# A change to a kernel

A Trainium2 kernel in Tile. Each change is traced through the code before it is run; then its result is given, and at the end why.

## The inputs

From the reference program:

~~~python
D_MODEL = 1024
BATCH = 1
SEQ = 512
DEPTH = 1
DEC_BATCH = 1
DEC_SEQ = 512
PAST_LEN = 128
A_HEADS = 8
A_HEAD_DIM = 64
A_WIDTH = A_HEADS * A_HEAD_DIM
DECAY_LORA = 64
ICLR_LORA = 64
GATE_LORA = 160
GN_EPS = 64e-5
B_HEADS = 8
Q_RANK = 256
KV_RANK = 128
QK_NOPE = 64
QK_ROPE = 32
V_DIM = 64
B_WIDTH = B_HEADS * V_DIM
ROPE_THETA = 10000.0
Q_BLOCK = 128
D_FF = ((8 * D_MODEL // 3 + 255) // 256) * 256
RMS_EPS = 1e-6
SHIFT_WIDTH = 3 * A_WIDTH + 2 * DECAY_LORA + 2 * ICLR_LORA + GATE_LORA
IN_SPLITS = (2 * D_MODEL, SHIFT_WIDTH, Q_RANK, KV_RANK, QK_ROPE)
N_IN = sum(IN_SPLITS)
A_SPLITS = (A_WIDTH, A_WIDTH, A_WIDTH, DECAY_LORA, DECAY_LORA, ICLR_LORA, ICLR_LORA, GATE_LORA)
kernel_name = "hybrid_rwkv7_mla_gated_encoder"
_drawn_inputs = setup_inputs
def setup_inputs(seed: int = 0) -> dict:
    key = jax.random.key(seed)
    ks = jax.random.split(key, 32)
    f32 = jnp.float32
    def nrm(k, shape, scale):
        return jax.random.normal(k, shape, f32) * scale
    return {
        "x_prompt": nrm(ks[0], (BATCH, SEQ, D_MODEL), 1.0),
        "x_sample": nrm(ks[1], (DEC_BATCH, DEC_SEQ, D_MODEL), 1.0),
        "norm_mix_g": 1.0 + nrm(ks[2], (DEPTH, D_MODEL), 0.02),
        "w_in": nrm(ks[3], (DEPTH, D_MODEL, N_IN), D_MODEL ** -0.5),
        "shift_mu": 0.3 + nrm(ks[4], (DEPTH, 2, SHIFT_WIDTH), 0.1),
        "decay_w2": nrm(ks[5], (DEPTH, 2, DECAY_LORA, A_WIDTH), 0.1 * DECAY_LORA ** -0.5),
        "decay_w0": nrm(ks[6], (DEPTH, 2, A_WIDTH), 1.0),
        "iclr_a2": nrm(ks[7], (DEPTH, 2, ICLR_LORA, A_WIDTH), 0.1 * ICLR_LORA ** -0.5),
        "iclr_a0": nrm(ks[8], (DEPTH, 2, A_WIDTH), 0.5),
        "gate_g2": nrm(ks[9], (DEPTH, GATE_LORA, A_WIDTH), GATE_LORA ** -0.5),
        "k_k": 0.85 + nrm(ks[10], (DEPTH, A_WIDTH), 0.05),
        "k_a": 1.0 + nrm(ks[11], (DEPTH, A_WIDTH), 0.05),
        "r_k": nrm(ks[12], (DEPTH, A_HEADS, A_HEAD_DIM), 0.1),
        "gn_g": 1.0 + nrm(ks[13], (DEPTH, A_WIDTH), 0.02),
        "gn_b": nrm(ks[14], (DEPTH, A_WIDTH), 0.02),
        "w_oa": nrm(ks[15], (DEPTH, A_WIDTH, D_MODEL), A_WIDTH ** -0.5),
        "q_norm_g": 1.0 + nrm(ks[16], (DEPTH, Q_RANK), 0.02),
        "w_uq": nrm(ks[17], (DEPTH, Q_RANK, B_HEADS * (QK_NOPE + QK_ROPE)), Q_RANK ** -0.5),
        "kv_norm_g": 1.0 + nrm(ks[18], (DEPTH, KV_RANK), 0.02),
        "w_ukv": nrm(ks[19], (DEPTH, KV_RANK, B_HEADS * (QK_NOPE + V_DIM)), KV_RANK ** -0.5),
        "w_ob": nrm(ks[20], (DEPTH, B_WIDTH, D_MODEL), B_WIDTH ** -0.5),
        "w_out": nrm(ks[21], (DEPTH, D_MODEL, D_MODEL), D_MODEL ** -0.5),
        "norm_ffn_g": 1.0 + nrm(ks[22], (DEPTH, D_MODEL), 0.02),
        "w_gu": nrm(ks[23], (DEPTH, D_MODEL, 2 * D_FF), D_MODEL ** -0.5),
        "w_down": nrm(ks[24], (DEPTH, D_FF, D_MODEL), D_FF ** -0.5),
        "final_norm_g": 1.0 + nrm(ks[25], (D_MODEL,), 0.02),
    }
def setup_inputs(seed=0):
    import zlib
    import numpy as np
    out = dict(_drawn_inputs(seed))
    spreads = {}
    factors = {'norm_mix_g': 4.338,
     'decay_w2': 8.0,
     'iclr_a2': 6.636,
     'k_k': 31.681,
     'gn_g': 119.031,
     'gn_b': 125.605,
     'q_norm_g': 8.0,
     'kv_norm_g': 8.0,
     'norm_ffn_g': 15.726,
     'final_norm_g': 22.095}
    for name, (base, spread) in spreads.items():
        noise = np.random.default_rng([zlib.crc32(name.encode()), seed]).standard_normal(out[name].shape)
        drawn = base * np.exp(spread * noise) if base else spread * noise
        out[name] = __import__('jax').numpy.asarray(drawn.astype(out[name].dtype))
    for name, factor in factors.items():
        out[name] = (out[name] * factor).astype(out[name].dtype)
    return out
~~~

## The kernel

This version passes the check below. Parts that the changes do not touch are left out, as marked.

~~~python
import math
from contextlib import ExitStack
import numpy as np
import concourse.bass as bass
import concourse.tile as tile
from concourse import mybir
from concourse._compat import with_exitstack
F32 = mybir.dt.float32
F32R = mybir.dt.float32r
AF = mybir.ActivationFunctionType
ALU = mybir.AluOpType
AX = mybir.AxisListType
PSUM = bass.MemoryType.PSUM
DRAM = bass.MemoryType.DRAM
P = 128
NB = 2
S = 512
D = 1024
KD = D // P
FF = 2816
NFF = FF // P
CH = 64
NCH = S // CH
NPAIR = 4
KAPPA = math.exp(-0.5)
RMS_EPS = 1e-6
GN_EPS = 64e-5
QSCALE = 96 ** -0.5
C_GMIX, C_GFFN, C_MU0, C_MU1, C_KK, C_KA, C_RK, C_GNG, C_GNB, C_W0, C_A0, C_QG, C_KVG = (
    0, 8, 16, 32, 48, 52, 56, 60, 64, 68, 76, 84, 86)
NCOL = 87
NF = 4
NST = 1
PSTAG = ("mg", 2)
ALAG = 2
NSTART = 27
L1, L2, L3 = 0.8, 0.7, 0.9
TL = 42
SLACK = 1.4
SLS = 1.4
PB = (4, 1)
PCE = lambda nc: nc.gpsimd
PRE = lambda nc: nc.vector
QLE = lambda nc: nc.vector
NT = 2
NBLK = 6
GD = 2
TCARGS = dict(schedule_with_timeline_sim=True)
LSPLIT = lambda nc: ((nc.gpsimd, 0, 16),)
T_W, T_A, T_G, T_X, T_R, T_K, T_V = 0, 1, 2, 3, 4, 8, 12
@with_exitstack
def trunk(ctx, tc, outs, x, w_in, w2, g2, w_uq, w_ukk, w_ukv, w_oab, w_out, w_gu, w_down,
# ... lines 53 to 55 left out
    def pool(stack, name, bufs=1, **kw):
        return stack.enter_context(tc.tile_pool(name=name, bufs=bufs, reuse_waits="tile", **kw))
    def ppool(stack, name, bufs=1):
        return stack.enter_context(tc.tile_pool(name=name, bufs=bufs, space=PSUM, reuse_waits="tile"))
    pe = {"cost": 0.0, "now": 0.0, "pin": False}
    def pin(ins, cost):
        if pe["pin"]:
            tc.keep_in_program_order(ins)
        pe["cost"] += cost
    def mm(out, lhsT, rhs, start=True, stop=True, **kw):
        n = math.prod(rhs.shape[1:]) * (1 if rhs.dtype == F32R else 4) / 2400
        pin(nc.tensor.matmul(out, lhsT, rhs, start=start, stop=stop, **kw), n if out.shape[0] > 64 else n / 2)
    def tr4(ps, src):
        for t in range(4):
            pin(nc.tensor.transpose(ps[:, t * P:(t + 1) * P], src(t), idn), P / 1200)
    def split(hi, lo, src, eng=None):
        nc.scalar.copy(hi, src)
        (eng or nc.vector).tensor_sub(lo, src, hi)
    def mm3(out, whi, wlo, xhi, xlo, start=True, stop=True, **kw):
        mm(out, whi, xhi, start=start, stop=False, **kw)
        yield 0
        mm(out, whi, xlo, start=False, stop=False, **kw)
        yield 0
        mm(out, wlo, xhi, start=False, stop=stop, **kw)
        yield 0
    const = pool(ctx, "const")
    dram = pool(ctx, "dram", space=DRAM)
    col = const.tile([P, NCOL], F32, name="col")
    nc.sync.dma_start(col, cols)
    idn = const.tile([P, P], F32, name="idn")
    nc.sync.dma_start(idn, ident)
    def cc(i, n=1, rows=slice(0, P)):
        return col[rows, i:i + n]
    c0 = const.tile([P, 16], F32, name="c0")
    half = const.tile([P, 16], F32, name="half")
    oka = const.tile([P, 4], F32, name="oka")
# ... lines 92 to 95 left out
    ones = const.tile([P, 1], F32, name="ones")
    nc.gpsimd.memset(ones, 1.0)
    mhalf = const.tile([P, 16], F32, name="mhalf")
    nc.gpsimd.memset(mhalf, -0.5)
    rwkv_in = [[dram.tile([P, 8, S], F32, name=f"rwkv_in{b}{p}") for p in range(NPAIR)] for b in range(NB)]
    gate_d = [[dram.tile([P, 2, S], F32, name=f"gate_d{b}{j}") for j in range(KD)] for b in range(NB)]
    o_d = [[dram.tile([P, S], F32, name=f"o_d{b}{p}") for p in range(NPAIR)] for b in range(NB)]
    y_d = [[dram.tile([P, S], F32, name=f"y_d{b}{p}") for p in range(NPAIR)] for b in range(NB)]
    def rstd_cols(dst, ss, n, scale, eps):
        nc.vector.tensor_scalar(dst, ss, scale, eps, op0=ALU.mult, op1=ALU.add)
        nc.gpsimd.tensor_tensor(dst, dst, mhalf[:, :n], op=ALU.pow)
    def row_stats(pp, sq, nh, name):
        ps = pp.tile([P, 512], F32, tag="mg", name=f"ss_{name}")
        sel = blk2sb if nh == 2 else ones
        for t in range(4):
            mm(ps[:, t * nh:(t + 1) * nh], sq[:, t * P:(t + 1) * P], sel)
        return ps[:, :4 * nh]
    def bcast_rows(sp, pp, rn, nh, name, rbtag):
        rb = sp.tile([P, S], F32, tag=rbtag[0], bufs=rbtag[1], name=f"rb_{name}")
        rb = rb.rearrange("p (t h c) -> p t h c", t=4, h=nh)
        nc.scalar.copy(rb, rn.rearrange("p (t h) -> p t h", t=4).unsqueeze(3).to_broadcast([P, 4, nh, P // nh]))
        ps = pp.tile([P, 512], F32, tag="mg", name=f"rbp_{name}")
        tr4(ps, lambda t: rb[:, t].rearrange("p h c -> p (h c)"))
        return ps
# ... lines 120 to 148 left out
    msk = cp.tile([P, P], F32, name="msk")
    nc.sync.dma_start(msk, mask2)
    rst = cp.tile([P, S], F32, name="rst")
    nc.sync.dma_start(rst, reset)
    b64 = cp.tile([P, P], F32, name="b64")
    nc.sync.dma_start(b64, blk64)
    blk2sb = cp.tile([P, 2], F32, name="blk2sb")
# ... lines 156 to 158 left out
    def pf(name):
        return psf.tile([P, S], F32, tag="f", bufs=NF, name=name)
    def mg(name):
        return psf.tile([P, S], F32, tag="mg", bufs=2, name=name)
    class _MG:
        def tile(self, shape, dt, tag=None, name=None):
            return mg(name)
    class _PS:
        def tile(self, shape, dt, tag=None, name=None):
            return psf.tile([P, S], F32, tag=PSTAG[0], bufs=PSTAG[1], name=name)
    class _PF:
        def tile(self, shape, dt, tag=None, name=None):
            return pf(name)
    e_d = [dram.tile([32, CH, CH], F32, name=f"e_d{i}") for i in range(2)]
    nt_d = [dram.tile([32, CH, CH], F32, name=f"nt_d{i}") for i in range(2)]
    bo_d = [[dram.tile([P, S], F32, name=f"bo_d{b}{p}") for p in range(NPAIR)] for b in range(NB)]
    mla_d = [dram.tile([P, 3, S], F32, name=f"mla_d{b}") for b in range(NB)]
    kr_d = [dram.tile([64, S], F32, name=f"kr_d{b}") for b in range(NB)]
# ... lines 177 to 180 left out
    h_hi = [hp.tile([P, KD, S], F32R, name=f"h_hi{b}") for b in range(NB)]
    h_lo = [hp.tile([P, KD, S], F32R, name=f"h_lo{b}") for b in range(NB)]
    wp = pool(hst, "w1", side="right")
    def norm_T(t, xt, sp, newps, gcol, hi, lo, name):
        ss = sp.tile([P, 1], F32, tag="nss", bufs=4, name=f"nss_{name}{t}")
        ht = sp.tile([P, D], F32, tag="nh", bufs=2, name=f"nh_{name}{t}")
# ... lines 187 to 189 left out
        ts = slice(t * P, (t + 1) * P)
        for g in range(2):
# ... lines 192 to 194 left out
            sc = sp.tile([P, 4, P], F32, tag="nsc", bufs=2, name=f"nsc_{name}{t}{g}")
# ... lines 196 to 199 left out
    def proj(ti, name):
        res = [pf(f"pj_{name}{b}") for b in range(NB)]
        wt = []
        for q in range(2):
            raw = wp.tile([P, 4 * P], F32, tag="wraw", bufs=2, name=f"wraw_{name}{q}")
            nc.sync.dma_start(raw, w_in[ti][:, q * 512:(q + 1) * 512])
            hi = wp.tile([P, 4 * P], F32R, tag="whi", bufs=2, name=f"whi_{name}{q}")
            lo = wp.tile([P, 4 * P], F32R, tag="wlo", bufs=2, name=f"wlo_{name}{q}")
# ... lines 208 to 216 left out
    def sh(name):
        return wp.tile([P, S], F32, tag="sh", bufs=2, name=name)
    def shifted(out, ps, ti, rows=slice(0, P)):
        nc.scalar.activation(out[rows], ps[rows], AF.Copy, scale=c0[rows, ti:ti + 1])
        nc.vector.scalar_tensor_tensor(out=out[rows, 1:S], in0=ps[rows, 0:S - 1], scalar=cc(C_MU0 + ti, 1, rows),
                                       in1=out[rows, 1:S], op0=ALU.mult, op1=ALU.add)
        nc.vector.scalar_tensor_tensor(out=out[rows, 0:S - 1], in0=ps[rows, 1:S], scalar=cc(C_MU1 + ti, 1, rows),
                                       in1=out[rows, 0:S - 1], op0=ALU.mult, op1=ALU.add)
    def rkv_tiles(p):
        for i, ti in enumerate((T_R, T_K, T_V)):
            for b, ps in enumerate((yield from proj(7 + 3 * p + i, f"rkv{p}{i}"))):
                t = sh(f"shr{p}{i}{b}")
                shifted(t, ps, ti + p)
                nc.sync.dma_start(rwkv_in[b][p][:, i], t)
    def gate_tile(j, e):
        for b, ps in enumerate((yield from proj(19 + 2 * j + e, f"gt{j}{e}"))):
            t = sh(f"gtt{j}{e}{b}")
            nc.scalar.activation(t, ps, AF.Tanh, scale=0.5)
            nc.sync.dma_start(gate_d[b][j][:, e], t)
    def mla_tiles():
        for i in range(3):
            for b, ps in enumerate((yield from proj(i, f"mla{i}"))):
                t = sh(f"mla{i}{b}")
                nc.scalar.copy(t, ps)
                nc.sync.dma_start(mla_d[b][:, i], t)
    with ExitStack() as s0:
        xp = pool(s0, "xp")
        xts = []
        for b in range(NB):
            xt = []
            for t in range(4):
                xtile = xp.tile([P, D], F32, tag="x", bufs=8, name=f"x{b}{t}")
# ... lines 249 to 254 left out
    def lora_phase():
        with ExitStack() as sl:
            lp = pool(sl, "lora")
            lw = [[lp.tile([P, S], F32R, name=f"lw{b}{i}") for i in range(2)] for b in range(NB)]
            la = [[lp.tile([P, S], F32R, name=f"la{b}{i}") for i in range(2)] for b in range(NB)]
            lg = [[lp.tile([P, S], F32R, name=f"lg{b}{i}") for i in range(2)] for b in range(NB)]
            lx = [[lp.tile([P, S], F32R, name=f"lx{b}{i}") for i in range(2)] for b in range(NB)]
            tosb = lp.tile([64, S], F32, name="tosb")
# ... lines 263 to 292 left out
            w2hi = lp.tile([P, 4, S], F32R, name="w2hi")
            w2lo = lp.tile([P, 4, S], F32R, name="w2lo")
            g2hi = lp.tile([P, 2, S], F32R, name="g2hi")
            g2lo = lp.tile([P, 2, S], F32R, name="g2lo")
            for i in range(4):
                t = lp.tile([P, S], F32, tag="raw", bufs=2, name=f"w2raw{i}")
                nc.sync.dma_start(t, w2[i])
                split(w2hi[:, i], w2lo[:, i], t)
            for i in range(2):
                t = lp.tile([P, S], F32, tag="raw", bufs=2, name=f"g2raw{i}")
                nc.sync.dma_start(t, g2[i])
                split(g2hi[:, i], g2lo[:, i], t)
            for p in range(NPAIR):
                for b in range(NB):
                    sl_p = slice(p * P, (p + 1) * P)
                    for i in range(4):
# ... lines 309 to 311 left out
                        t = lp.tile([P, S], F32, tag="lut", bufs=4, name=f"lut{b}{p}{i}")
# ... lines 313 to 321 left out
                    t = lp.tile([P, S], F32, tag="lut", bufs=4, name=f"lugt{b}{p}")
# ... lines 323 to 327 left out
    def attn_norms(ap, b):
        def nsq(nm):
            return ap.tile([P, S], F32, tag="nsq", bufs=1, name=nm)
        def normed(i0, n, gcol, dsts, nm):
            pq = ap.tile([P, n, S], F32, tag="pq", name=f"pq{nm}")
            nc.sync.dma_start(pq, mla_d[b][:, i0:i0 + n])
            rn = ap.tile([P, 8], F32, tag="rn", bufs=2, name=f"rn{nm}")
            for i in range(n):
                sq = nsq(f"sq{nm}{i}")
                nc.scalar.activation(sq, pq[:, i], AF.Square)
                yield 10 if i == 0 else 1.5
                ps = pf(f"ss_{nm}{i}")
                for t in range(4):
                    mm(ps[:, t:t + 1], sq[:, t * P:(t + 1) * P], ones)
                nc.scalar.copy(rn[:, i * 4:i * 4 + 4], ps[:, :4])
            if n == 2:
                nc.vector.tensor_add(rn[:, :4], rn[:, :4], rn[:, 4:])
            rstd_cols(rn[:, :4], rn[:, :4], 4, 1.0 / (n * P), RMS_EPS)
            yield 4
            rb = bcast_rows(ap, _PF(), rn[:, :4], 1, nm, ("qf", 1))
            for i in range(n):
                t = nsq(f"nf{nm}{i}")
                nc.vector.scalar_tensor_tensor(out=t, in0=pq[:, i], scalar=cc(gcol + i), in1=rb,
                                               op0=ALU.mult, op1=ALU.mult)
                split(*dsts[i], t)
            yield 1
        qn = [[ap.tile([P, S], F32R, tag=f"qn{i}{j}", name=f"qn{b}{i}{j}") for j in range(2)] for i in range(2)]
        yield from normed(0, 2, C_QG, qn, f"q{b}")
        kvn = [ap.tile([P, S], F32R, tag=f"kvn{j}", name=f"kvn{b}{j}") for j in range(2)]
        yield from normed(2, 1, C_KVG, [kvn], f"k{b}")
        return qn, kvn
    def attn_v(ap, b, kvn):
        wv = ap.tile([P, S], F32, tag="pr", bufs=ALAG + 1, name=f"wv{b}")
        nc.sync.dma_start(wv, w_ukv)
        wvh = ap.tile([P, S], F32R, tag="qh", bufs=2, name=f"wvh{b}")
        wvl = ap.tile([P, S], F32R, tag="ql", bufs=2, name=f"wvl{b}")
        split(wvh, wvl, wv)
        vt = ap.tile([P, 4, S], F32, tag="vt", name=f"vt{b}")
# ... lines 366 to 371 left out
        kr = ap.tile([64, S], F32, tag="pr", bufs=ALAG + 1, name=f"kr{b}")
        nc.sync.dma_start(kr, kr_d[b])
        kt = [[ap.tile([P, S], F32R, tag=f"kt{e}{j}", name=f"kt{b}{e}{j}") for j in range(2)] for e in range(2)]
# ... lines 375 to 379 left out
    def attn_k(ap, b, p, kvn):
        wk = ap.tile([P, P], F32, tag="wk", bufs=2, name=f"wk{b}{p}")
        nc.sync.dma_start(wk, w_ukk[p])
        wkh = ap.tile([P, P], F32R, tag="wkh", bufs=2, name=f"wkh{b}{p}")
        wkl = ap.tile([P, P], F32R, tag="wkl", bufs=2, name=f"wkl{b}{p}")
        split(wkh, wkl, wk)
        ps = pf(f"kps{b}{p}")
        yield from mm3(ps, wkh, wkl, kvn[0], kvn[1])
        return ps
    def attn_kt(kt, ps):
        for e in range(2):
            rows = slice(0, 64) if e == 0 else slice(64, 128)
            nc.scalar.copy(kt[e][0][rows], ps[rows])
            nc.vector.tensor_sub(kt[e][1][rows], ps[rows], kt[e][0][rows])
    def attn_q(ap, b, hd, qn, tab):
        wq = ap.tile([P, 2 * P], F32, tag="wq", bufs=2, name=f"wq{b}{hd}")
        nc.sync.dma_start(wq, w_uq[hd])
        wqh = ap.tile([P, 2 * P], F32R, tag="wqh", bufs=2, name=f"wqh{b}{hd}")
        wql = ap.tile([P, 2 * P], F32R, tag="wql", bufs=2, name=f"wql{b}{hd}")
        split(wqh, wql, wq, QLE(nc))
        ps = pf(f"qps{b}{hd}")
# ... lines 401 to 403 left out
        qf = ap.tile([P, S], F32, tag="qf", bufs=1, name=f"qf{b}{hd}")
        nc.vector.tensor_mul(qf, ps, tab[hd % 2])
        qh = ap.tile([P, S], F32R, tag="qh", bufs=2, name=f"qh{b}{hd}")
        ql = ap.tile([P, S], F32R, tag="ql", bufs=2, name=f"ql{b}{hd}")
        split(qh, ql, qf, QLE(nc))
        return qh, ql, pe["now"] + pe["cost"] + 2.6
    def attention(ap, tab):
        pending = []
        def finish():
# ... lines 413 to 428 left out
            ob = ap.tile([P, S], F32, tag="pr", bufs=ALAG + 1, name=f"ob{b}{p}")
# ... lines 430 to 432 left out
        for b in range(NB):
# ... lines 434 to 438 left out
            for hd in range(8):
                qh, ql, at = q
                e = hd % 2
                if e == 0:
                    pT = [ap.tile([P, 4, S], F32, tag="pT", bufs=2, name=f"pT{b}{hd + i}") for i in range(2)]
                for qb in range(4):
# ... lines 445 to 448 left out
                    mx = ap.tile([P, 4], F32, tag="mx", bufs=4, name=f"mx{b}{hd}{qb}")
                    nc.vector.reduce_max(mx[:, 0:1], sc, axis=AX.X)
                    nc.vector.tensor_scalar_mul(mx[:, 1:2], mx[:, 0:1], -QSCALE)
                    pr = ap.tile([P, S], F32, tag="pr", bufs=ALAG + 1, name=f"pr{b}{hd}{qb}")
# ... lines 453 to 477 left out
    zf = rp.tile([P, S], F32, tag="tmp", bufs=NT, name="zf")
    nc.gpsimd.memset(zf, 0.0)
    zr = rp.tile([P, P], mybir.dt.bfloat16, tag="zr", name="zr")
# ... lines 481 to 484 left out
    NI = 2
    HA, HB = slice(0, 64), slice(64, 128)
    Q = [slice(i * 32, i * 32 + 32) for i in range(4)]
    def tr_halves(name, src, dsts):
        ps = mg(name)
        tr4(ps, lambda t: src[:, t * P:(t + 1) * P])
        for dst, h in dsts:
            d2 = dst.rearrange("p (t o) k -> p o t k", o=2)
            for o in range(2):
                nc.scalar.copy(d2[:, o], ps[o * 64:(o + 1) * 64].rearrange("p (t c) -> p t c", t=4)[:, :, h * 64:(h + 1) * 64])
    class Unit:
        count = 0
        def __init__(self, b, p):
            self.b, self.p, self.nm = b, p, f"{b}{p}"
            self.par = Unit.count % 2
            Unit.count += 1
        def tmp(self, name):
            return rp.tile([P, S], F32, tag="tmp", bufs=NT, name=f"{name}{self.nm}")
        def prep(self, free):
            b, p, nm, tmp = self.b, self.p, self.nm, self.tmp
            kra, krb, arb, bka, bkb = [], [], [], [], []
            x3 = rp.tile([P, 3, S], F32, tag="rkv", bufs=1, name=f"rkv{nm}")
# ... lines 507 to 515 left out
            rn = rp.tile([P, 8], F32, tag="rn", bufs=2, name=f"rn{nm}")
# ... lines 517 to 520 left out
            nkk = rp.tile([P, S], F32, tag="nkk", bufs=1, name=f"nkk{nm}")
# ... lines 522 to 530 left out
            for d in range(NI):
                def rev(t):
                    return t[:, ::-1] if d else t
                c_ = tmp(f"c{d}")
                nc.sync.dma_start(c_, rwkv_in[b][p][:, 3 + d])
                a_ = rp.tile([P, S], F32, tag="a", bufs=1, name=f"a{nm}{d}")
                nc.sync.dma_start(a_, rwkv_in[b][p][:, 5 + d])
                nc.vector.tensor_tensor_scan(c_, rst, c_, 0.0, op0=ALU.mult, op1=ALU.add)
                pp_ = rp.tile([P, NCH, CH + 1], F32, tag="pp", bufs=2, name=f"pp{nm}{d}")
# ... lines 540 to 542 left out
                bt_ = rp.tile([P, S], F32, tag="bt", bufs=2, name=f"bt{nm}{d}")
                nc.vector.scalar_tensor_tensor(out=bt_, in0=rev(nkk), scalar=-1.0, in1=a_, op0=ALU.mult, op1=ALU.mult)
                nc.vector.tensor_mul(bt_, bt_, c_)
                kt_ = rp.tile([P, S], F32, tag="kt", bufs=2, name=f"kt{nm}{d}")
# ... lines 547 to 551 left out
            sva = rp.tile([P, NI, NCH, CH], F32, tag="sva", bufs=2, name=f"sva{nm}")
            svb = rp.tile([P, NI, NCH, CH], F32, tag="svb", bufs=2, name=f"svb{nm}")
            pc = rp.tile([P, NI, NCH], F32, tag="pc", bufs=2, name=f"pc{nm}")
# ... lines 555 to 557 left out
            for d, (rev, pp_, bt_, kt_) in enumerate(halves):
                ka_ = rp.tile([P, NCH, P], F32, tag="kra", bufs=4, name=f"kra{nm}{d}")
                kb_ = rp.tile([P, NCH, P], F32, tag="krb", bufs=4, name=f"krb{nm}{d}")
# ... lines 561 to 565 left out
                nt_ = rp.tile([P, NCH, CH], F32, tag="nt", bufs=1, name=f"nt{nm}{d}")
                rb_ = rp.tile([P, NCH, CH], F32, tag="arb", bufs=4, name=f"arb{nm}{d}")
# ... lines 568 to 584 left out
            for d, (rev, pp_, bt_, kt_) in enumerate(halves):
# ... lines 586 to 597 left out
                ba_ = rp.tile([P, NCH, CH], F32, tag="bka", bufs=4, name=f"bka{nm}{d}")
                bb_ = rp.tile([P, NCH, CH], F32, tag="bkb", bufs=4, name=f"bkb{nm}{d}")
# ... lines 600 to 616 left out
        def lanes(self):
            nm = self.nm
            nt, ed = nt_d[self.par], e_d[self.par]
            lane = rp.tile([P, 32, 32], F32, tag="lane", bufs=1, name=f"lane{nm}")
# ... lines 621 to 625 left out
            for eng, m0, m1 in LSPLIT(nc):
                el = rp.tile([P, m1 - m0, 32], F32, tag=f"el{m0}", bufs=1, name=f"el{nm}{m0}")
# ... lines 628 to 632 left out
            for s in range(31):
                n = 31 - s
                for eng, m0, m1, el in els:
# ... lines 636 to 638 left out
                    lt = rp.tile([P, 144], F32, tag=f"lt{m0}", bufs=1, name=f"lt{nm}{s}{m0}")
# ... lines 640 to 651 left out
        def merge(self):
# ... lines 653 to 655 left out
            for i in range(NI):
                e_ = rp.tile([P, NCH, CH], F32, tag="e", bufs=4, name=f"e{nm}{i}")
                def tmp3(name):
                    return rp.tile([P, NCH, 32], F32, tag=name, bufs=1, name=f"{name}{nm}{i}")
# ... lines 660 to 681 left out
        def state(self):
            nm, sva, svb, pc, ee = self.nm, self.sva, self.svb, self.pc, self.ee
            kra, krb, arb, bka, bkb = self.kra, self.krb, self.arb, self.bka, self.bkb
            op = psf.tile([P, S], F32, tag="o", bufs=1, name=f"o{nm}")
# ... lines 686 to 688 left out
            for c in range(NCH):
                s1 = psf.tile([P, NI, CH], F32, tag="st", bufs=NST, name=f"s1{nm}{c}")
# ... lines 691 to 693 left out
                rs_ = rp.tile([P, NI, CH], F32, tag="rs", bufs=3, name=f"rs{nm}{c}")
                nc.vector.tensor_copy(rs_, s1)
                def oslice(i):
                    cn = c if i == 0 else NCH - 1 - c
                    return slice(cn * CH, (cn + 1) * CH)
                def orev(i, t):
                    return t if i == 0 else t[:, ::-1]
# ... lines 701 to 707 left out
                if not last:
                    sp_ = rp.tile([P, NI, CH], F32, tag="rs", bufs=3, name=f"sp{nm}{c}")
# ... lines 710 to 712 left out
                s2 = psf.tile([P, NI, CH], F32, tag="st", bufs=NST, name=f"s2{nm}{c}")
# ... lines 714 to 719 left out
                if not last:
                    s3 = psf.tile([P, NI, CH], F32, tag="st", bufs=NST, name=f"s3{nm}{c}")
# ... lines 722 to 732 left out
        def post(self):
            b, p, nm = self.b, self.p, self.nm
            def tmp(name):
                return rp.tile([P, S], F32, tag="pt", bufs=1, name=f"{name}{nm}")
            os_ = rp.tile([P, S], F32, tag="os", bufs=1, name=f"os{nm}")
            nc.scalar.copy(os_, self.op)
            yield 1
            mp = psf.tile([P, S], F32, tag=PSTAG[0], bufs=PSTAG[1], name=f"mp{nm}")
# ... lines 741 to 747 left out
            rn = rp.tile([P, 8], F32, tag="rnp", bufs=2, name=f"gnr{nm}")
# ... lines 749 to 755 left out
    NU = len(units)
    def has(*k):
        return lambda: k in done
    def state_thread():
        for i in range(NU):
            yield has("merge", i)
            yield has("prep", i)
            yield 1
            yield from units[i].state()
            done.add(("state", i))
    def post_thread():
        for i in range(NU):
            yield has("state", i)
            yield from units[i].post()
            done.add(("post", i))
    def prep_thread():
        for i, (_, p) in enumerate(order):
            yield has("rkv", p)
            yield from units[i].prep(has("state", i - 2) if i > 1 else 0)
            done.add(("prep", i))
    def merge_thread():
        for i in range(NU):
            yield has("lanes", units[i].nm)
            yield "at", solved[units[i].nm]
            yield from units[i].merge()
            done.add(("merge", i))
    def fill_thread():
# ... lines 783 to 785 left out
        yield from mla_tiles()
        for j in range(KD):
            for e in range(2):
                yield from gate_tile(j, e)
        hst.close()
        with ExitStack() as sa:
            ap = pool(sa, "attn", side="right")
            tab = []
            for e, src in enumerate((te, to)):
                t = ap.tile([P, S], F32, name=f"tab{e}")
                nc.sync.dma_start(t, src)
                tab.append(t)
            yield from attention(ap, tab)
        mtiles(sw, 1, side="right")
        wop.append(pool(sw, "wo", side="right"))
        wq.append(wo_quarter(0, 0))
    def combine(b, cp_, newps, m):
        yo = [[cp_.tile([P, NPAIR, S], F32R, name=f"yo{b}{e}{j}") for j in range(2)] for e in range(2)]
        for e in (1, 0):
            for p in range(NPAIR):
                t = cp_.tile([P, S], F32, tag="ld", bufs=2, name=f"ld{b}{e}{p}")
                nc.sync.dma_start(t, (y_d, o_d)[e][b][p])
                if e == 0:
                    bg = cp_.tile([P, 2, S], F32, tag="g3", bufs=2, name=f"bg{b}{p}")
                    nc.sync.dma_start(bg[:, 0], bo_d[b][p])
                    nc.sync.dma_start(bg[:, 1], rwkv_in[b][p][:, 7])
                    nc.gpsimd.tensor_add(t, t, bg[:, 0])
                    nc.vector.tensor_mul(t, t, bg[:, 1])
                split(yo[e][0][:, p], yo[e][1][:, p], t)
        yield 8
        for j in range(KD):
            g_ = cp_.tile([P, 2, S], F32, tag="g3", bufs=2, name=f"g3{j}{b}")
            nc.sync.dma_start(g_, gate_d[b][j])
            for e in (1, 0):
                raw = cp_.tile([P, 4 * P], F32, tag="raw", bufs=2, name=f"wab{b}{j}{e}")
                nc.sync.dma_start(raw, w_oab[j][:, e * 512:(e + 1) * 512])
                wt = [cp_.tile([P, 4 * P], F32R, tag=f"w{i}", bufs=2, name=f"wab{b}{j}{e}{i}") for i in range(2)]
                split(*wt, raw)
                ps = newps(f"pab{j}{b}{e}")
                for k in range(NPAIR):
                    ws = slice(k * P, (k + 1) * P)
                    yield from mm3(ps, wt[0][:, ws], wt[1][:, ws], yo[e][0][:, k], yo[e][1][:, k],
                                   start=(k == 0), stop=(k == NPAIR - 1))
                nc.vector.scalar_tensor_tensor(out=g_[:, e], in0=g_[:, e], scalar=1.0, in1=ps,
                                               op0=ALU.add, op1=ALU.mult)
            nc.gpsimd.tensor_add(g_[:, 0], g_[:, 0], g_[:, 1])
            nc.scalar.activation(m[0][:, j], g_[:, 0], AF.Copy, scale=0.5)
            nc.vector.scalar_tensor_tensor(out=m[1][:, j], in0=g_[:, 0], scalar=0.5, in1=m[0][:, j],
                                           op0=ALU.mult, op1=ALU.subtract)
    p4 = ctx.enter_context(ExitStack())
    x2 = []
    mt = [None, None]
    m0st = ExitStack()
    def mtiles(st, b, **kw):
        mp_ = pool(st, f"m{b}", **kw)
        mt[b] = [mp_.tile([P, KD, S], F32R, name=f"m{b}{j}") for j in range(2)]
    sw = ExitStack()
    wop, wq = [], []
    def wo_quarter(b, q):
        hi = wop[0].tile([P, KD, 256], F32R, tag="woh", bufs=2, name=f"woh{b}{q}")
        lo = wop[0].tile([P, KD, 256], F32R, tag="wol", bufs=2, name=f"wol{b}{q}")
        for k2 in range(KD // 2):
            ks = slice(k2 * 2, k2 * 2 + 2)
            raw = wop[0].tile([P, 2, 256], F32, tag="raw", bufs=2, name=f"wor{b}{q}{k2}")
            nc.sync.dma_start(raw, w_out[ks, :, q * 256:(q + 1) * 256].rearrange("k p c -> p k c"))
            split(hi[:, ks], lo[:, ks], raw)
        return hi, lo
    def combine_thread():
        for i in range(NU):
            yield has("post", i)
        yield has("attn", 0)
        rst_.close()
        x2p = pool(p4, "x2p")
        x2.extend(x2p.tile([P, D], F32, name=f"x2_{t}") for t in range(8))
        for t in range(8):
            nc.sync.dma_start(x2[t], x[t // 4, (t % 4) * P:(t % 4 + 1) * P, :])
        mtiles(m0st, 0)
        with ExitStack() as s3:
            yield from combine(0, pool(s3, "c30"), mg, mt[0])
    done.add(("rkv", 0))
    drive([(200000, state_thread()), (150000, post_thread()), (120000, merge_thread()),
           (100000, prep_thread()), (0, fill_thread()), (0, combine_thread())])
    front.close()
    ps4 = ppool(p4, "ps4")
    BANKS = ("b0", "b1", "b2", "b3")
    rot = [0]
    def dn(name):
        rot[0] += 1
        return ps4.tile([P, 512], F32, tag=BANKS[rot[0] % 4], bufs=2, name=name)
    def run(gen):
        for _ in gen:
            pass
    def mm3x(*a, **kw):
        run(mm3(*a, **kw))
    def project(b, qs=range(4)):
        for q in qs:
            wh, wl = wq.pop() if wq else wo_quarter(b, q)
            for t in range(4):
                ts = slice(t * P, (t + 1) * P)
                ps = dn(f"pwo{b}{t}{q}")[:, 0:256]
                for k in range(KD):
                    mm3x(ps, mt[b][0][:, k, ts], mt[b][1][:, k, ts], wh[:, k], wl[:, k],
                         start=(k == 0), stop=(k == KD - 1))
                xv = x2[b * 4 + t][:, q * 256:(q + 1) * 256]
                nc.vector.tensor_add(xv, xv, ps)
    project(0)
    m0st.close()
    with ExitStack() as s3:
        run(combine(1, pool(s3, "c31", side="right"), dn, mt[1]))
        wq.append(wo_quarter(1, 0))
    KH = KD // 2
    def operand(pl, name):
        return [pl.tile([P, KH, S], F32R, name=f"{name}{i}") for i in range(2)]
    b1p = pool(p4, "b1p")
    B11, B21 = operand(b1p, "B11"), operand(b1p, "B21")
    fw = pool(p4, "fw")
    nst = ExitStack()
    np_ = pool(nst, "np4")
    def normed(b, t):
        xt, name = x2[b * 4 + t], f"{b}{t}"
        ss = np_.tile([P, 1], F32, tag="nss", bufs=4, name=f"nssf{name}")
        ht = np_.tile([P, D], F32, tag="nh", bufs=1, name=f"nhf{name}")
        nc.scalar.activation(ht, xt, AF.Square, accum_out=ss)
        rstd_cols(ss, ss, 1, 1.0 / D, RMS_EPS)
        nc.vector.tensor_scalar_mul(ht, xt, ss)
        res = []
        for g in range(2):
            ps = dn(f"nt_f{name}{g}")
            tr4(ps, lambda i: ht[:, (g * 4 + i) * P:(g * 4 + i + 1) * P])
            sc = np_.tile([P, KH, P], F32, tag="nsc", bufs=4, name=f"nscf{name}{g}")
            nc.vector.tensor_mul(sc, ps.rearrange("p (k t) -> p k t", k=KH),
                                 cc(C_GFFN + g * KH, KH).unsqueeze(2).to_broadcast([P, KH, P]))
            res.append(sc)
        return res
    def first_norm(t):
        ts = slice(t * P, (t + 1) * P)
        for dst, sc in zip((B11, B21), normed(0, t)):
            split(dst[0][:, :, ts], dst[1][:, :, ts], sc, nc.gpsimd)
    def second_norm(t):
        ts = slice(t * P, (t + 1) * P)
        b12, b22 = normed(1, t)
        b11h, b11l, b21h, b21l = (o[i][:, :, ts] for o in (B11, B21) for i in range(2))
        t_ = np_.tile([P, KH, P], F32, tag="nt", bufs=2, name=f"ntf{t}")
        def out(dst, src, eng):
            split(dst[0][:, :, ts], dst[1][:, :, ts], src, eng)
        out(B22, b22, nc.gpsimd)
        nc.vector.tensor_sub(t_, b12, b11h)
        nc.vector.tensor_sub(t_, t_, b11l)
        out(T1, t_, nc.gpsimd)
        nc.gpsimd.tensor_sub(b12, b22, b12)
        out(T3, b12, nc.vector)
        nc.vector.tensor_sub(t_, b22, t_)
        out(T2, t_, nc.vector)
        nc.gpsimd.tensor_sub(t_, b21h, t_)
        nc.gpsimd.tensor_add(t_, t_, b21l)
        out(T4, t_, nc.vector)
    def fw_raw(src, name):
        raw = fw.tile([P, D], F32, tag="raw", bufs=3, name=name)
        nc.sync.dma_start(raw, src)
        return raw
    def block(src, name):
        hi = fw.tile([P, 512], F32R, tag="bhi", bufs=NBLK, name=f"{name}h")
        lo = fw.tile([P, 512], F32R, tag="blo", bufs=NBLK, name=f"{name}l")
        split(hi, lo, src)
        return hi, lo
    def a_blocks(j):
        g, u = fw_raw(w_gu[j, 0], f"graw{j}"), fw_raw(w_gu[j, 1], f"uraw{j}")
        a11, a12, a21, a22 = g[:, :512], g[:, 512:], u[:, :512], u[:, 512:]
        def tmp(i):
            return fw.tile([P, 512], F32, tag="s", bufs=3, name=f"s{i}_{j}")
        yield block(a11, f"a11_{j}")
        s1, s2 = tmp(1), tmp(2)
        nc.gpsimd.tensor_add(s1, a21, a22)
        nc.gpsimd.tensor_sub(s2, s1, a11)
        yield block(s1, f"S1_{j}")
        yield block(s2, f"S2_{j}")
        yield block(a12, f"a12_{j}")
        s4 = tmp(4)
        nc.gpsimd.tensor_sub(s4, a12, s2)
        yield block(s4, f"S4_{j}")
        s3 = tmp(3)
        nc.gpsimd.tensor_sub(s3, a11, a21)
        yield block(s3, f"S3_{j}")
        yield block(a22, f"a22_{j}")
    a_d = [dram.tile([P, NB, S], F32, name=f"a_d{j}") for j in range(NFF)]
    def prod(ps, wt, op_, first):
        for k in range(KH):
            mm3x(ps, wt[0][:, k * P:(k + 1) * P], wt[1][:, k * P:(k + 1) * P], op_[0][:, k], op_[1][:, k],
                 start=(first and k == 0), stop=False, skip_group_check=True)
    ev = {}
    def bank(i, name):
        return ps4.tile([P, S], F32, tag=BANKS[i], bufs=2, name=name)
    def gate_up(j):
        blk = a_blocks(j)
        c11 = bank(0, f"pgA{j}")
        prod(c11, next(blk), B11, True)
        p1 = ev["p"].tile([P, S], F32, tag="p1", bufs=2, name=f"p1_{j}")
        nc.scalar.copy(p1, c11)
        yield
        y = bank(1, f"pgB{j}")
        prod(y, next(blk), T1, True)
        p5 = ev["p"].tile([P, S], F32, tag="p5", bufs=2, name=f"p5_{j}")
        nc.scalar.copy(p5, y)
        nc.gpsimd.tensor_add(p5, p5, p1)
        yield
        a = ev["p"].tile([P, NB, S], F32, tag="a", bufs=2, name=f"a{j}")
        x_ = bank(2, f"pgC{j}")
        prod(x_, next(blk), T2, True)
        nc.vector.tensor_add(a[:, 1], x_, p1)
        yield
        prod(c11, next(blk), B21, False)
        nc.scalar.activation(a[:, 0], c11, AF.Silu)
        yield
        prod(y, next(blk), B22, False)
        nc.vector.tensor_add(a[:, 1], a[:, 1], y)
        nc.scalar.activation(a[:, 1], a[:, 1], AF.Silu)
        yield
        prod(x_, next(blk), T3, False)
        nc.vector.tensor_add(p5, p5, x_)
        nc.vector.tensor_mul(a[:, 1], a[:, 1], p5)
        wt = next(blk)
        yield
        prod(x_, wt, T4, False)
        nc.vector.tensor_add(p1, p1, x_)
        nc.vector.tensor_mul(a[:, 0], a[:, 0], p1)
        nc.sync.dma_start(a_d[j], a)
    project(1, range(2))
    for t in range(4):
        first_norm(t)
    project(1, range(2, 4))
    sw.close()
    tp_ = ctx.enter_context(ExitStack())
    tpp = pool(tp_, "tpp", side="right")
    B22, T1, T2, T3, T4 = (operand(tpp, n) for n in ("B22", "T1", "T2", "T3", "T4"))
    for t in range(4):
        second_norm(t)
    nst.close()
    evst = ExitStack()
    ev["p"] = pool(evst, "evp")
    st = [gate_up(j) for j in range(NFF)]
    for j in range(NFF):
        for i in range(7):
            next(st[j], None)
            if j and i == 1:
                next(st[j - 1], None)
    next(st[-1], None)
    tp_.close()
    fp = pool(p4, "fp", side="right")
    groups = [[0]] + [list(range(g, min(g + GD, NFF))) for g in range(1, NFF, GD)]
    fg = fin = None
    for gi, grp in enumerate(groups):
        acts, wds = [], []
        for j in grp:
            pieces = []
            for nm, src in (("a", a_d[j].rearrange("p b s -> p (b s)")), ("d", w_down[j])):
                if gi == 0:
                    raw = fw_raw(src, f"{nm}raw{j}")
                    pieces.append([block(raw[:, i * 512:(i + 1) * 512], f"{nm}{j}{i}") for i in range(2)])
                else:
                    raw = fp.tile([P, D], F32, tag="raw", bufs=3, name=f"{nm}raw{j}")
                    nc.sync.dma_start(raw, src)
                    hi = fp.tile([P, 2, 512], F32R, tag=f"{nm}hi", bufs=4, name=f"{nm}hi{j}")
                    lo = fp.tile([P, 2, 512], F32R, tag=f"{nm}lo", bufs=4, name=f"{nm}lo{j}")
                    r2 = raw.rearrange("p (i c) -> p i c", i=2)
                    split(hi, lo, r2)
                    pieces.append([(hi[:, i], lo[:, i]) for i in range(2)])
            acts.append(pieces[0]), wds.append(pieces[1])
        if gi == 1:
            evst.close()
            fin = pool(p4, "fin")
            fg = fin.tile([P, D], F32, name="fg")
            nc.sync.dma_start(fg, fng)
        lastg = gi == len(groups) - 1
        for tt in range(8):
            b, t = tt // 4, tt % 4
            ts = slice(t * P, (t + 1) * P)
            for hf in range(2):
                ps = dn(f"pdn{gi}{tt}{hf}")
                for n in range(len(grp)):
                    mm3x(ps, acts[n][b][0][:, ts], acts[n][b][1][:, ts], *wds[n][hf],
                         start=(n == 0), stop=(n == len(grp) - 1))
                xv = x2[tt][:, hf * 512:(hf + 1) * 512]
                nc.vector.tensor_add(xv, xv, ps)
            if lastg:
                ss = fin.tile([P, 1], F32, tag="fss", bufs=2, name=f"fss{tt}")
                junk = fin.tile([P, D], F32, tag="fj", bufs=1, name=f"fj{tt}")
                nc.scalar.activation(junk, x2[tt], AF.Square, accum_out=ss)
                rstd_cols(ss, ss, 1, 1.0 / D, RMS_EPS)
                nc.vector.scalar_tensor_tensor(out=x2[tt], in0=x2[tt], scalar=ss, in1=fg, op0=ALU.mult, op1=ALU.mult)
                nc.sync.dma_start((out_p, out_s)[b][t * P:(t + 1) * P, :], x2[tt])
def layout(i):
    f = np.float32
# ... lines 1078 to 1081 left out
    A = 2048
    kr = 4384 + np.arange(32)
    rot = np.concatenate([kr[16:], kr[:16]])
    cols = [4000 + np.arange(128), 4128 + np.arange(128), 4256 + np.arange(128), None,
            3584 + np.arange(128), 3712 + np.arange(128), 3840 + np.arange(128)]
    for p in range(4):
        for o in (0, 512, 1024):
            cols.append(A + o + p * 128 + np.arange(128))
    for j in range(8):
        cols.append(j * 128 + np.arange(128))
        cols.append(1024 + j * 128 + np.arange(128))
    wt = np.zeros((len(cols), P, KD, P), f)
    for t, c in enumerate(cols):
        if c is None:
            c = np.concatenate([kr, rot, 3968 + np.arange(32)])
        wt[t, :, :, :len(c)] = w[:, c].reshape(KD, P, len(c)).transpose(1, 0, 2)
# ... lines 1098 to 1122 left out
    def put(c, v):
        v = v.reshape(-1, P).T
        cl[:, c:c + v.shape[1]] = v
# ... lines 1126 to 1169 left out
def kernel(**inputs):
# ... lines 1171 to 1174 left out
    for k, v in layout(inputs).items():
        arrays[f"in_{k}"] = v
        args[k] = nc.dram_tensor(f"in_{k}", v.shape, mybir.dt.from_np(v.dtype), kind="ExternalInput").ap()
    outs = [nc.dram_tensor(f"out_{i}", (S, D), F32, kind="ExternalOutput").ap() for i in range(NB)]
# ... lines 1179 to 1183 left out
~~~

## The check

Each version is built for the chip and then run in the instruction-level simulator with its race detector on. The run must end, and the outputs must be finite and agree with the reference within bounds. A version can fail by a data race, a semaphore race, a deadlock, NaN or inf, wrong values, a read of memory that it has not written, or a refusal by the build. The simulator fills memory that was never written with NaN and refuses most reads of bytes that still belong to an earlier tile. Tile gives a tile its slot at its first write; tiles of one tag take their slots in the order in which the code first writes them, while other ready work may be reordered; a deadlock over slots is found when the kernel is built. The race detector takes semaphore waits and drains, with what follows from them, as order. Queue order serves between TensorE's matmuls and transposes, except in the row-tile case below; on another engine it does not order a compute instruction's write after an earlier compute instruction's read, whatever the distance. It also counts as data races, when nothing orders them, two engines on one PSUM bank and 32-partition quadrant, reads included; two matmuls from different row tiles of one tiling mode into one bank and quadrant; and two Pool instructions in which different Q7 cores both read or both write the same 16 partitions, the cores being counted from each operand's start partition. A wait on an engine's compute instruction covers its earlier compute instructions. Most reads of SBUF or PSUM bytes last written under another tensor's name are refused, padding included.

## Change 1, to the kernel above

~~~diff
--- before.py
+++ after.py
@@ -43,8 +43,7 @@
 PRE = lambda nc: nc.vector
 QLE = lambda nc: nc.vector
 NT = 2
-NBLK = 6
-GD = 2
+NBLK = 5
 TCARGS = dict(schedule_with_timeline_sim=True)
 LSPLIT = lambda nc: ((nc.gpsimd, 0, 16),)
 T_W, T_A, T_G, T_X, T_R, T_K, T_V = 0, 1, 2, 3, 4, 8, 12
@@ -796,6 +795,7 @@
                 nc.sync.dma_start(t, src)
                 tab.append(t)
             yield from attention(ap, tab)
+        fwr.append(pool(ctx, "fwr", side="right"))
         mtiles(sw, 1, side="right")
         wop.append(pool(sw, "wo", side="right"))
         wq.append(wo_quarter(0, 0))
@@ -840,7 +840,7 @@
         mp_ = pool(st, f"m{b}", **kw)
         mt[b] = [mp_.tile([P, KD, S], F32R, name=f"m{b}{j}") for j in range(2)]
     sw = ExitStack()
-    wop, wq = [], []
+    wop, wq, fwr = [], [], []
     def wo_quarter(b, q):
         hi = wop[0].tile([P, KD, 256], F32R, tag="woh", bufs=2, name=f"woh{b}{q}")
         lo = wop[0].tile([P, KD, 256], F32R, tag="wol", bufs=2, name=f"wol{b}{q}")
@@ -877,18 +877,17 @@
             pass
     def mm3x(*a, **kw):
         run(mm3(*a, **kw))
-    def project(b, qs=range(4)):
-        for q in qs:
-            wh, wl = wq.pop() if wq else wo_quarter(b, q)
-            for t in range(4):
-                ts = slice(t * P, (t + 1) * P)
-                ps = dn(f"pwo{b}{t}{q}")[:, 0:256]
-                for k in range(KD):
-                    mm3x(ps, mt[b][0][:, k, ts], mt[b][1][:, k, ts], wh[:, k], wl[:, k],
-                         start=(k == 0), stop=(k == KD - 1))
-                xv = x2[b * 4 + t][:, q * 256:(q + 1) * 256]
-                nc.vector.tensor_add(xv, xv, ps)
-    project(0)
+    def project(b, q, ws, ts_=range(4)):
+        for t in ts_:
+            ts = slice(t * P, (t + 1) * P)
+            ps = dn(f"pwo{b}{t}{q}")[:, 0:256]
+            for k in range(KD):
+                mm3x(ps, mt[b][0][:, k, ts], mt[b][1][:, k, ts], ws[0][:, k], ws[1][:, k],
+                     start=(k == 0), stop=(k == KD - 1))
+            xv = x2[b * 4 + t][:, q * 256:(q + 1) * 256]
+            nc.vector.tensor_add(xv, xv, ps)
+    for q in range(4):
+        project(0, q, wq.pop() if wq else wo_quarter(0, q))
     m0st.close()
     with ExitStack() as s3:
         run(combine(1, pool(s3, "c31", side="right"), dn, mt[1]))
@@ -896,9 +895,9 @@
     KH = KD // 2
     def operand(pl, name):
         return [pl.tile([P, KH, S], F32R, name=f"{name}{i}") for i in range(2)]
-    b1p = pool(p4, "b1p")
-    B11, B21 = operand(b1p, "B11"), operand(b1p, "B21")
-    fw = pool(p4, "fw")
+    bst = ExitStack()
+    bp_ = pool(bst, "bp")
+    B11, B21, B22, T1 = (operand(bp_, n) for n in ("B11", "B21", "B22", "T1"))
     nst = ExitStack()
     np_ = pool(nst, "np4")
     def normed(b, t):
@@ -912,7 +911,7 @@
         for g in range(2):
             ps = dn(f"nt_f{name}{g}")
             tr4(ps, lambda i: ht[:, (g * 4 + i) * P:(g * 4 + i + 1) * P])
-            sc = np_.tile([P, KH, P], F32, tag="nsc", bufs=4, name=f"nscf{name}{g}")
+            sc = np_.tile([P, KH, P], F32, tag=f"nsc{g}", bufs=(4, 2)[g], name=f"nscf{name}{g}")
             nc.vector.tensor_mul(sc, ps.rearrange("p (k t) -> p k t", k=KH),
                                  cc(C_GFFN + g * KH, KH).unsqueeze(2).to_broadcast([P, KH, P]))
             res.append(sc)
@@ -921,26 +920,30 @@
         ts = slice(t * P, (t + 1) * P)
         for dst, sc in zip((B11, B21), normed(0, t)):
             split(dst[0][:, :, ts], dst[1][:, :, ts], sc, nc.gpsimd)
+    def combo(dst, t, src, eng):
+        ts = slice(t * P, (t + 1) * P)
+        split(dst[0][:, :, ts], dst[1][:, :, ts], src, eng)
     def second_norm(t):
         ts = slice(t * P, (t + 1) * P)
         b12, b22 = normed(1, t)
-        b11h, b11l, b21h, b21l = (o[i][:, :, ts] for o in (B11, B21) for i in range(2))
-        t_ = np_.tile([P, KH, P], F32, tag="nt", bufs=2, name=f"ntf{t}")
-        def out(dst, src, eng):
-            split(dst[0][:, :, ts], dst[1][:, :, ts], src, eng)
-        out(B22, b22, nc.gpsimd)
-        nc.vector.tensor_sub(t_, b12, b11h)
-        nc.vector.tensor_sub(t_, t_, b11l)
-        out(T1, t_, nc.gpsimd)
+        combo(B22, t, b22, nc.gpsimd)
+        t1 = np_.tile([P, KH, P], F32, tag="nt", bufs=2, name=f"ntf{t}")
+        nc.vector.tensor_sub(t1, b12, B11[0][:, :, ts])
+        nc.vector.tensor_sub(t1, t1, B11[1][:, :, ts])
+        combo(T1, t, t1, nc.gpsimd)
         nc.gpsimd.tensor_sub(b12, b22, b12)
-        out(T3, b12, nc.vector)
-        nc.vector.tensor_sub(t_, b22, t_)
-        out(T2, t_, nc.vector)
-        nc.gpsimd.tensor_sub(t_, b21h, t_)
-        nc.gpsimd.tensor_add(t_, t_, b21l)
-        out(T4, t_, nc.vector)
+        return b12
+    def other_combos(t, t3):
+        ts = slice(t * P, (t + 1) * P)
+        combo(T3, t, t3, nc.vector)
+        nc.vector.tensor_add(t3, t3, B11[0][:, :, ts])
+        nc.vector.tensor_add(t3, t3, B11[1][:, :, ts])
+        combo(T2, t, t3, nc.vector)
+        nc.gpsimd.tensor_sub(t3, B21[0][:, :, ts], t3)
+        nc.gpsimd.tensor_add(t3, t3, B21[1][:, :, ts])
+        combo(T4, t, t3, nc.gpsimd)
     def fw_raw(src, name):
-        raw = fw.tile([P, D], F32, tag="raw", bufs=3, name=name)
+        raw = fwr[0].tile([P, D], F32, tag="raw", bufs=3, name=name)
         nc.sync.dma_start(raw, src)
         return raw
     def block(src, name):
@@ -949,17 +952,22 @@
         split(hi, lo, src)
         return hi, lo
     def a_blocks(j):
-        g, u = fw_raw(w_gu[j, 0], f"graw{j}"), fw_raw(w_gu[j, 1], f"uraw{j}")
-        a11, a12, a21, a22 = g[:, :512], g[:, 512:], u[:, :512], u[:, 512:]
+        g = fw_raw(w_gu[j, 0], f"graw{j}")
+        a11, a12 = g[:, :512], g[:, 512:]
         def tmp(i):
             return fw.tile([P, 512], F32, tag="s", bufs=3, name=f"s{i}_{j}")
         yield block(a11, f"a11_{j}")
+        if j < 2:
+            yield block(a12, f"a12_{j}")
+        u = fw_raw(w_gu[j, 1], f"uraw{j}")
+        a21, a22 = u[:, :512], u[:, 512:]
         s1, s2 = tmp(1), tmp(2)
         nc.gpsimd.tensor_add(s1, a21, a22)
         nc.gpsimd.tensor_sub(s2, s1, a11)
         yield block(s1, f"S1_{j}")
         yield block(s2, f"S2_{j}")
-        yield block(a12, f"a12_{j}")
+        if j > 1:
+            yield block(a12, f"a12_{j}")
         s4 = tmp(4)
         nc.gpsimd.tensor_sub(s4, a12, s2)
         yield block(s4, f"S4_{j}")
@@ -982,23 +990,31 @@
         p1 = ev["p"].tile([P, S], F32, tag="p1", bufs=2, name=f"p1_{j}")
         nc.scalar.copy(p1, c11)
         yield
+        def left():
+            prod(c11, next(blk), B21, False)
+            a = ev["p"].tile([P, NB, S], F32, tag="a", bufs=2, name=f"a{j}")
+            nc.scalar.activation(a[:, 0], c11, AF.Silu)
+            return a
+        if j < 2:
+            a = left()
+            yield
         y = bank(1, f"pgB{j}")
         prod(y, next(blk), T1, True)
         p5 = ev["p"].tile([P, S], F32, tag="p5", bufs=2, name=f"p5_{j}")
         nc.scalar.copy(p5, y)
+        yield
+        x_ = bank(2, f"pgC{j}")
+        prod(x_, next(blk), T2, True)
+        e1 = ev["p"].tile([P, S], F32, tag="e1", bufs=1, name=f"e1_{j}")
+        nc.vector.tensor_add(e1, x_, p1)
         nc.gpsimd.tensor_add(p5, p5, p1)
         yield
-        a = ev["p"].tile([P, NB, S], F32, tag="a", bufs=2, name=f"a{j}")
-        x_ = bank(2, f"pgC{j}")
-        prod(x_, next(blk), T2, True)
-        nc.vector.tensor_add(a[:, 1], x_, p1)
-        yield
-        prod(c11, next(blk), B21, False)
-        nc.scalar.activation(a[:, 0], c11, AF.Silu)
-        yield
+        if j > 1:
+            a = left()
+            yield
         prod(y, next(blk), B22, False)
-        nc.vector.tensor_add(a[:, 1], a[:, 1], y)
-        nc.scalar.activation(a[:, 1], a[:, 1], AF.Silu)
+        nc.vector.tensor_add(e1, e1, y)
+        nc.scalar.activation(a[:, 1], e1, AF.Silu)
         yield
         prod(x_, next(blk), T3, False)
         nc.vector.tensor_add(p5, p5, x_)
@@ -1009,30 +1025,52 @@
         nc.vector.tensor_add(p1, p1, x_)
         nc.vector.tensor_mul(a[:, 0], a[:, 0], p1)
         nc.sync.dma_start(a_d[j], a)
-    project(1, range(2))
+    wo1 = [wq.pop() if wq else wo_quarter(1, 0), wo_quarter(1, 1)]
+    for q in range(2):
+        for t in range(4):
+            project(1, q, wo1[q], [t])
+            if t % 2:
+                first_norm(q * 2 + t // 2)
+    wo1 = [wo_quarter(1, q) for q in (2, 3)]
+    t3 = []
     for t in range(4):
-        first_norm(t)
-    project(1, range(2, 4))
+        for q in (2, 3):
+            project(1, q, wo1[q - 2], [t])
+        if t:
+            t3.append(second_norm(t - 1))
     sw.close()
+    fw = pool(ctx, "fw", side="right")
     tp_ = ctx.enter_context(ExitStack())
     tpp = pool(tp_, "tpp", side="right")
-    B22, T1, T2, T3, T4 = (operand(tpp, n) for n in ("B22", "T1", "T2", "T3", "T4"))
-    for t in range(4):
-        second_norm(t)
-    nst.close()
+    T2, T3, T4 = (operand(tpp, n) for n in ("T2", "T3", "T4"))
+    for t in range(3):
+        other_combos(t, t3[t])
+    st = [gate_up(j) for j in range(NFF)]
     evst = ExitStack()
-    ev["p"] = pool(evst, "evp")
-    st = [gate_up(j) for j in range(NFF)]
+    class _EV:
+        def tile(self, *a, **kw):
+            if "q" not in ev:
+                nst.close()
+                ev["q"] = pool(evst, "evp")
+            return ev["q"].tile(*a, **kw)
+    ev["p"] = _EV()
+    t3.append(second_norm(3))
+    other_combos(3, t3[3])
+    for i in range(2):
+        for j in range(2):
+            next(st[j])
     for j in range(NFF):
-        for i in range(7):
+        for i in range(2 if j < 2 else 0, 7):
             next(st[j], None)
-            if j and i == 1:
+            if j and i == 2:
                 next(st[j - 1], None)
     next(st[-1], None)
     tp_.close()
-    fp = pool(p4, "fp", side="right")
-    groups = [[0]] + [list(range(g, min(g + GD, NFF))) for g in range(1, NFF, GD)]
-    fg = fin = None
+    evst.close()
+    bst.close()
+    fp = pool(p4, "fp")
+    groups = [[0]] + [[g, g + 1] for g in range(1, NFF - 3, 2)] + [[NFF - 3, NFF - 2, NFF - 1]]
+    fg = None
     for gi, grp in enumerate(groups):
         acts, wds = [], []
         for j in grp:
@@ -1051,9 +1089,7 @@
                     pieces.append([(hi[:, i], lo[:, i]) for i in range(2)])
             acts.append(pieces[0]), wds.append(pieces[1])
         if gi == 1:
-            evst.close()
-            fin = pool(p4, "fin")
-            fg = fin.tile([P, D], F32, name="fg")
+            fg = fp.tile([P, D], F32, name="fg")
             nc.sync.dma_start(fg, fng)
         lastg = gi == len(groups) - 1
         for tt in range(8):
@@ -1067,8 +1103,8 @@
                 xv = x2[tt][:, hf * 512:(hf + 1) * 512]
                 nc.vector.tensor_add(xv, xv, ps)
             if lastg:
-                ss = fin.tile([P, 1], F32, tag="fss", bufs=2, name=f"fss{tt}")
-                junk = fin.tile([P, D], F32, tag="fj", bufs=1, name=f"fj{tt}")
+                ss = fp.tile([P, 1], F32, tag="fss", bufs=2, name=f"fss{tt}")
+                junk = fp.tile([P, D], F32, tag="fj", bufs=1, name=f"fj{tt}")
                 nc.scalar.activation(junk, x2[tt], AF.Square, accum_out=ss)
                 rstd_cols(ss, ss, 1, 1.0 / D, RMS_EPS)
                 nc.vector.scalar_tensor_tensor(out=x2[tt], in0=x2[tt], scalar=ss, in1=fg, op0=ALU.mult, op1=ALU.mult)
~~~

### Trace

1. Hunks in order.
 - `NBLK = 5`; `GD` goes.
 - `fwr` pool (tag `raw`, 3 x 4096 bytes) opens on the right side, after attention and before `m1` and `wo`.
 - `project` takes one quarter, its weights and a list of `t`.
 - `bp` holds B11, B21, B22 and T1 on the left.
 - `nsc` splits into `nsc0` (4) and `nsc1` (2).
 - `second_norm` returns `b12`; `other_combos` forms T3, T2 and T4.
 - `a_blocks` loads `u` later, and `a12` comes early for `j < 2`.
 - `gate_up` gets `left()` and an `e1` tile.
 - Project and norms interleave; `fw` and `tpp` sit on the right; `evp` opens lazily.
 - `fp` moves left, the last group has three members, and `fin` merges into `fp`.

2. Space while `rp` lives. The new right side is `fwr` 12288, `m1` 32768 and `wo` 16384+16384+4096=36864, together 81920. Does that exceed what stood beside `rp` before? The printed `attn` tiles sum to 81088. `h_hi`/`h_lo` are 65536 and `w1` is 4 x 4096=16384, also 81920; `hst.close()` comes inside `fill_thread`, so `w1` was open beside `rp`, and `hp` appears to be. The lines that open `hp` and `rp` are left out. On that reading the new peak equals a peak already accommodated.

3. Space in combine 0: right 81920, `x2p` 32768, `m0` 32768, `c30` 32768+4096+8192+4096+8192=57344. Sum 204800. Printed const is about 1120, and the mask tiles about 3104 if still open: 209024. The Trainium skill's SBUF page gives about 208 KiB usable, 212992. It fits by about 3968, less what the left-out lines may add.

4. Space at the norms: left `x2p` 32768, `bp` 4 x 16384=65536, `np4` 128+4096+8192+4096+4096=20608. Right at the widest: `fwr` 12288, `fw` 5 x 4096+6144=26624, `tpp` 49152. Sum 206976, with const 208096; 211200 even if the masks stayed. While `wo` and `m1` are open the right side is smaller, 81920 against 88064. `evp` is 4096+4096+2048+8192=18432, less than the `np4` it replaces. `fp` is about 84 KiB after `bp` has gone. All fit.

5. Are pools closed in stack order on each side? Right: `fwr`, `m1`, `wo`, then `c31` opened and closed; `sw.close()` removes `wo` and `m1`; `fw`, `tpp`; `tp_.close()`; at the end `fw`, `fwr`. Left: `x2p`, `bp`, `np4`; `nst.close()` inside `_EV.tile`, then `evp`; `evst.close()`, `bst.close()`, `fp`. Each close takes the top of its side.

6. Does `nst.close()` come before a use of `np4`? The first `ev["p"].tile` is `p1_0`, in the first `next(st[0])`. Before that stand `t3.append(second_norm(3))` and `other_combos(3, t3[3])`. No later code names `np_`, so this closes.

7. Output weights. `wq` holds (0,0), popped at q=0; (0,1) to (0,3) follow; (1,0) is appended after combine 1 and popped into `wo1[0]`, with (1,1) beside it. Two slots hold both. (1,2) and (1,3) are requested after every matmul of the earlier pair has been written. The `first_norm` index `q * 2 + t // 2` at t=1,3 gives 0,1 then 2,3: all four, reading x2[0..3] finished by `project(0, ...)`.

8. Does `second_norm` read x2 too early? At t=1 it runs for 0, after quarters 2 and 3 of t=0; t=2 and t=3 give 1 and 2; row 3 follows the loop. Quarters 0 and 1 were done for all t. Each x2 tile is complete.

9. Slots of `nsc0`: four from first_norm are released by their splits. Then b12 of t=0,1,2 stay live and t=3 takes the fourth, so no slot waits on a later release. `nsc1` b22 is last read in `nc.gpsimd.tensor_sub(b12, b22, b12)` in the same call. `nt` is read by the T1 split in that call.

10. Algebra. T1 = b12-b11 and T3 = b22-b12. Old T2 = b22-T1 = b22-b12+b11; new `t3` + B11 hi + B11 lo is the same. T4 = b21-T2 from `B21[0] - t3`, then plus `B21[1]`. The T3 split reads `t3` before the in-place add, and Tile orders that write after the read. All operands are in SBUF from partition 0, legal for Pool and VectorE; each Pool core touches its own 16 partitions.

11. Does the block order match the products? For j<2 the yields are a11, a12, S1, S2, S4, S3, a22, against B11, B21, T1, T2, B22, T3, T4. For j>1 they are a11, S1, S2, a12, S4, S3, a22, against B11, T1, T2, B21, B22, T3, T4. Each pairs correctly.

12. Step counts: `gate_up` has six yields, so seven `next` calls finish it. j=0 and j=1 make two early calls, then `range(2, 7)` gives five. j=2 and j=21 make seven from 0. The extra `next(st[j - 1], None)` meets an exhausted generator and returns None, in the old loop too. Every `a_d[j]` is written.

13. `raw` slots: g0, g1, u0 fill three. u1 comes at call 2 of j=1; g0's last reader is `tensor_sub(s3, a11, a21)` in call 5 of j=0, already written. g2 takes the next freed slot, after earlier readers. No circle. `s`: s3 needs s1's slot, whose readers are s2 and the S1 split, both earlier. `bhi` blocks are consumed one by one; a11_0, a11_1, a12_0, a12_1 fit in five.

14. Values in `gate_up`. `p1` copies a11·B11 before `left()` accumulates. `e1` = S2T2+p1, then adds y after S4·B22: the old a[:, 1]. `p5` is copied from y before B22, gets p1, then x_ after T3. `p1` takes x_ after T4. `e1` has one slot: e1_0 ends at call 4 of j=0, and e1_1 begins at call 3 of j=1, later. Tags `a`, `p1` and `p5` have two slots; j=2 waits on j=0's finish, already written. Both halves of `a` are written before the DMA.

15. PSUM: b0 serves c11 of j=0 and j=1 in two slots, b1 and b2 one pair each. The start=False matmuls follow a first_mm group in the same bank, and no other group opens in that tile's bank. By the Trainium skill's PSUM page the bits then stay set and the matmul adds. The VectorE ops take one PSUM input each.

16. Down projection: groups [0], [1,2]..[17,18], [19,20,21] cover 22. Group 0 needs four `bhi` blocks of five. The last group needs three of four `ahi` slots; j21 waits on group [17,18], whose matmuls are earlier. `fg` is DMA-written before `lastg`. `evst` closes after the last a_d store is written, and the DRAM read of a_d depends on that store through its tile.

17. Weighing: no fault found. The riskiest new access is `p1_0` in bytes of `np4` freed lazily; step 6 closes it through `other_combos(3, t3[3])` standing before the first `next`. The residual doubt is space around `fwr` beside `rp` and `c30`, which depends on left-out lines. The forecast is a pass.

Verdict before the run: it passes the check (chance of passing: 85 in 100).

### Result

The version passed the check.

## Why change 1 passed

A near version deadlocked:

~~~text
DeadlockException: Deadlock detected!
Tile uraw1_12949 (needed by I-12950, InstDMACopy from kernel.py::947) is waiting for a slot of tag 'raw' of pool 'fwr' (bufs=3); all of that tag's slots are held by graw0_12920, graw1_12947, uraw0_12922.
If the tiles on a line above must be live at the same time, raise bufs= for their tag or give some of them another tag.
  line 1213, in kernel: with tile.TileContext(nc, **TCARGS) as tc:
~~~

From that version to this one:

~~~diff
--- before.py
+++ after.py
@@ -953,14 +953,16 @@
         return hi, lo
     def a_blocks(j):
-        g, u = fw_raw(w_gu[j, 0], f"graw{j}"), fw_raw(w_gu[j, 1], f"uraw{j}")
-        a11, a12, a21, a22 = g[:, :512], g[:, 512:], u[:, :512], u[:, 512:]
+        g = fw_raw(w_gu[j, 0], f"graw{j}")
+        a11, a12 = g[:, :512], g[:, 512:]
         def tmp(i):
             return fw.tile([P, 512], F32, tag="s", bufs=3, name=f"s{i}_{j}")
         yield block(a11, f"a11_{j}")
+        if j < 2:
+            yield block(a12, f"a12_{j}")
+        u = fw_raw(w_gu[j, 1], f"uraw{j}")
+        a21, a22 = u[:, :512], u[:, 512:]
         s1, s2 = tmp(1), tmp(2)
         nc.gpsimd.tensor_add(s1, a21, a22)
         nc.gpsimd.tensor_sub(s2, s1, a11)
-        if j < 2:
-            yield block(a12, f"a12_{j}")
         yield block(s1, f"S1_{j}")
         yield block(s2, f"S2_{j}")
~~~

The easiest place to break is the order of `raw` tiles in the warm-up, which calls `next(st[j])` alternately for j=0 and j=1. `fwr` gives `raw` three slots. Here the warm-up fetches only graw0 and graw1; uraw0 comes in the third call of j=0. The loop's `range(2 if j < 2 else 0, 7)` then finishes j=0 before j=1's third call fetches uraw1. graw0's last reader, `nc.gpsimd.tensor_sub(s3, a11, a21)`, is by then written. The deciding line is `u = fw_raw(w_gu[j, 1], f"uraw{j}")` after the early a12 yield; `s1, s2 = tmp(1), tmp(2)`, whose tiles need u, moved behind that yield with it.

The near version fetched g and u together, so its warm-up asked for graw0, uraw0, graw1, uraw1. The message names uraw1 waiting on exactly the first three. graw0 and uraw0 are held until s3_0 and a22_0. The likely rest of the cycle: the second calls also placed s1_1, s2_1 before s3_0 in tag `s`, which is first written in code order; s1_1 reads uraw1, so s3_0 cannot come first. The message gives only the slot holders. That tiles of one tag are first written in code order is the check's rule; the sequence is read from the code. Tile found it while building, so no program reached a chip.

The trace in hindsight. The forecast was right. Step 13 decided it. Its call numbers, like those of step 14, count from 0, as the loop's `i` does: uraw1 is fetched at i=2 of j=1, its third call, and s3_0 is formed at i=5 of j=0, its sixth. All seven calls of j=0 precede the third call of j=1. Step 14 holds by the same count: e1_0 is last read by the Silu at i=4 of j=0, and e1_1 is first written at i=3 of j=1, later. Step 13 found no circle but did not name the one that moving the `u` fetch, and s1 and s2 with it, avoids. Steps 2 and 3 rested on left-out lines for `rp`, `hp` and const; the pass settles that space doubt.

To carry over. When two generators sharing one slot tag are advanced alternately, list that tag's first writes in call order and check that the request beyond `bufs` comes after the last reader of an earlier tile, with no intermediate tile tag queued behind the waiting one.
